# A change to a kernel

A Trainium2 kernel in Tile for eight cores. Each change is traced through the code before it is run; then its result is given, and at the end why.

## The inputs

From the reference program:

~~~python
D_MODEL = 1024
BATCH = 1
SEQ = 512
DEPTH = 2
GRID_W = 64
D_FF = 2816
N_AB = (DEPTH + 1) // 2
N_C = DEPTH // 2
D_POOL = D_MODEL // 2
POOL_WINDOWS = (2, 4, 8, 16)
N_POOL_GROUPS = len(POOL_WINDOWS)
POOL_GROUP = D_POOL // N_POOL_GROUPS
D_SSM = D_MODEL - D_POOL
SSM_GROUP = 16
N_SSM_GROUPS = D_SSM // SSM_GROUP
SSM_STATE = 64
N_HEADS = 16
HEAD_DIM = D_MODEL // N_HEADS
D_ATTN = N_HEADS * HEAD_DIM
MAX_KH = 8
KW = 16
RMS_EPS = 1e-6
DT_MIN = 1e-3
DT_MAX = 1e-1
A_RE_MAX = -1e-4
kernel_name = 'hybrid_pool_s5_natten_macaron'
F32 = jnp.float32
_first_inputs = setup_float32
_narrow_inputs = setup_float32
~~~

The reference program's inputs, by name, type and shape, before any split over the cores:

~~~text
x: bfloat16 [1, 512, 1024]
norm_g: bfloat16 [2, 6, 1024]
ffn_w_gate: bfloat16 [2, 2, 1024, 2816]
ffn_w_up: bfloat16 [2, 2, 1024, 2816]
ffn_w_down: bfloat16 [2, 2, 2816, 1024]
ab_w_in: bfloat16 [1, 1024, 1024]
pool_w: bfloat16 [1, 4, 128, 128]
pool_scale: bfloat16 [1, 512]
ssm_A_re: bfloat16 [1, 2, 32, 64]
ssm_A_im: bfloat16 [1, 2, 32, 64]
ssm_log_dt: bfloat16 [1, 2, 32]
ssm_B_re: bfloat16 [1, 2, 32, 64, 16]
ssm_B_im: bfloat16 [1, 2, 32, 64, 16]
ssm_C_re: bfloat16 [1, 2, 32, 16, 64]
ssm_C_im: bfloat16 [1, 2, 32, 16, 64]
ssm_D: bfloat16 [1, 512]
ssm_w_glu: bfloat16 [1, 512, 512]
ssm_b_glu: bfloat16 [1, 512]
ab_w_out: bfloat16 [1, 1024, 1024]
na_w_qkv: bfloat16 [1, 1024, 3072]
na_rpb: bfloat16 [1, 16, 15, 31]
na_w_out: bfloat16 [1, 1024, 1024]
~~~

## The kernel

This version passes the check below. Parts that the changes do not touch are left out, as marked.

~~~python
import math
import ml_dtypes
import numpy as np
import concourse.bass as bass
from concourse import mybir
BF = mybir.dt.bfloat16
F32 = mybir.dt.float32
I32 = mybir.dt.int32
ALU = mybir.AluOpType
ACTF = mybir.ActivationFunctionType
AX = mybir.AxisListType
RG = [list(range(8))]
EPS = 1e-6
D = 1024
FF = 352
KT = [(0, 128), (128, 128), (256, 96)]
BLOCKS = [(0, [0, 1]), (1, [0, 1, 2]), (2, [1, 2, 3]), (3, [2, 3])]
TWO_PI_HI = 6.28125
TWO_PI_LO = 2.0 * math.pi - 6.28125
_8 = ("core_a", "core_b", "hbm")
def input_shard_spec():
    return {
# ... lines 23 to 38 left out
def _consts():
    ident = np.eye(128, dtype=np.float32)
    rev = ident[::-1]
    masks = []
    for b, ws in BLOCKS:
# ... lines 44 to 54 left out
    iota = np.broadcast_to(np.arange(64, dtype=np.float32), (128, 64))
    small = np.concatenate([ident, rev, iota], axis=1)
    band = np.zeros((4, 128, 4, 512), np.float32)
    for gi, w in enumerate((2, 4, 8, 16)):
        lo = w // 2
        hi = w - 1 - lo
        full = np.zeros((512, 512), np.float32)
        for t in range(512):
            s, e = max(t - lo, 0), min(t + hi + 1, 512)
            full[s:e, t] += 1.0 / (e - s)
            full[t, t] -= 1.0
# ... lines 66 to 68 left out
def kernel(tc, ins, outs):
    nc = tc.nc
    V, S, G, T = nc.vector, nc.scalar, nc.gpsimd, nc.tensor
# ... lines 72 to 77 left out
    with ExitStack() as es:
        W = es.enter_context(tc.sbuf_pool(name="wts", bufs=1))
        P1 = es.enter_context(tc.sbuf_pool(name="per", bufs=1))
        WK = es.enter_context(tc.sbuf_pool(name="wk", bufs=2))
        PS = es.enter_context(tc.psum_pool(name="ps", bufs=1))
        def ps_gu(dt=F32, shape=None):
            return PS.tile(shape or [128, 512], dt, name="gu", tag="gu", bufs=3)
        def ps_dn(dt=F32, shape=None):
            return PS.tile(shape or [128, 512], dt, name="dn", tag="dn", bufs=3)
        def ps_mx(dt=F32, shape=None):
            return PS.tile(shape or [128, 512], dt, name="mx", tag="mx", bufs=2)
        def warm(n, w=512, ps=None):
            b = ps or ps_dn()
            for i in range(n):
                T.matmul(b[:, 0:w], ones[:], busy[:, 0:w], start=True, stop=True)
        dma = nc.sync.dma_start
        flow, gate, marks = [], [None], {}
        SYNC = mybir.DependencyInfo(mybir.DependencyClass.Sync, mybir.DependencyReason.DATA)
        def bulk(**kw):
            d = nc.sync.dma_start(**kw)
            if gate[0]:
                tc.add_manual_dep(d.ins, gate[0].ins.name, SYNC, reason="load pacing")
                gate[0] = None
            if len(flow) >= 2:
                tc.add_manual_dep(d.ins, flow[-2].ins.name, SYNC, reason="load pacing")
            flow.append(d)
# ... lines 104 to 106 left out
        xa = P1.tile([64, 1024], BF, name="xa", tag="s_G1")
        dma(out=xa[:], in_=ins["x"][0])
        sm = P1.tile([128, 320], BF, name="sm")
        nc.scalar.dma_start(out=sm[:], in_=small_d[:])
        ident, rev, iota = sm[:, 0:128], sm[:, 128:256], sm[:, 256:320]
        gn = P1.tile([96, 128], BF, name="gn")
        dma(out=gn[:], in_=ins["norm_g"][:].rearrange("l i (k p) -> (l i k) p", p=128))
        ones = P1.tile([128, 128], BF, name="ones")
        V.memset(ones[:], 1.0)
        busy = P1.tile([128, 512], BF, name="busy")
        G.memset(busy[:], 1.0)
        half = P1.tile([128, 64], BF, name="half")
        V.memset(half[:], 0.5)
        ecst = P1.tile([128, 32], F32, name="ecst")
        V.memset(ecst[:], D * EPS)
        ebc = P1.tile([1, 2, 32], BF, name="ebc")
        EB = [ebc, ebc]
        def eps_bf(e, o):
            G.tensor_copy(o[:, 0], e)
            G.tensor_tensor(o[:, 1], e, o[:, 0], ALU.subtract)
        eps_bf(ecst[0:1], ebc)
        mhalf = P1.tile([128, 1], F32, name="mhalf")
        G.memset(mhalf[:], -0.5)
        pr = P1.tile([32, 128], BF, name="pr")
        V.memset(pr[:], 0.0)
        zz = P1.tile([2, 512], BF, name="zz")
        V.memset(zz[:], 0.0)
        ldt_b = P1.tile([128, 8], BF, name="ldt_b")
        def load_rows():
            for j, nm in ((0, "ssm_A_re"), (8, "ssm_A_im")):
                for hh in range(2):
                    nc.sync.dma_start(out=pr[j:j + 8, 64 * hh:64 * hh + 64], in_=ins[nm][0].rearrange("d g p -> (d g) p"))
            nc.sync.dma_start(out=ldt_b[:], in_=ins["ssm_log_dt"][0].rearrange("d g -> (d g)").partition_broadcast(128))
        wg, wu, wd = [], [], []
        def load_ffn(n, dma=bulk, dma2=None):
            l, i = n // 2, n % 2
            g = W.tile([128, 8, FF], BF, name=f"wg{n}", tag=f"wg{n % 3}")
            u = W.tile([128, 8, FF], BF, name=f"wu{n}", tag=f"wu{n % 3}")
            d = W.tile([128, 3, D], BF, name=f"wd{n}", tag=f"wd{n % 3}")
            gs = ins["ffn_w_gate"][l, i].rearrange("(k p) f -> p k f", p=128)
            us = ins["ffn_w_up"][l, i].rearrange("(k p) f -> p k f", p=128)
            def chunk(k0, k1, dma2=None):
                dma(out=g[:, k0:k1], in_=gs[:, k0:k1])
                (dma2 or dma)(out=u[:, k0:k1], in_=us[:, k0:k1])
            def down(after=None):
                ds_ = ins["ffn_w_down"][l, i]
                xs = [dma(out=d[:, k], in_=ds_[k * 128:k * 128 + 128]) for k in range(2)]
                xs.append(dma(out=d[0:96, 2], in_=ds_[256:352]))
                for x in xs if after else ():
                    tc.add_manual_dep(x.ins, after.ins.name, SYNC, reason="load pacing")
            for k in range(0, 4 if dma2 else 8, 2):
                chunk(k, k + 2, dma2)
            def rest(after):
                x = nc.sync.dma_start(out=g[:, 4:8], in_=gs[:, 4:8])
                tc.add_manual_dep(x.ins, after.ins.name, SYNC, reason="load pacing")
                dma(out=u[:, 4:8], in_=us[:, 4:8])
            if dma2:
                load_rows()
                ld.update(rest=rest, down=down)
            else:
                down()
            wg.append(g), wu.append(u), wd.append(d)
        load_ffn(0, dma, nc.scalar.dma_start)
        bst = P1.tile([128, 8, 16], BF, name="bst")
        cn1 = P1.tile([128, 128], BF, name="cn1")
        pr2 = P1.tile([32, 128], BF, name="pr2")
        V.memset(pr2[:], 0.0)
        brow = P1.tile([128, 512], BF, name="brow")
        wip = W.tile([128, 8, 128], BF, name="wip")
        wz = W.tile([128, 8, 128], BF, name="wz")
        wgr = W.tile([128, 64], BF, name="wgr")
        band = W.tile([128, 4, 512], BF, name="band")
        def load_small():
# ... lines 180 to 183 left out
            dsrc = ins["ssm_D"][0].rearrange("(g h) -> g h", h=16)
            dma(out=pr2[4:8].rearrange("g (t h) -> g t h", h=16), in_=dsrc.unsqueeze(1).to_broadcast([4, 8, 16]))
            dma(out=pr2[8:9, 0:64], in_=ins["pool_scale"][0].unsqueeze(0))
            dma(out=brow[64:65], in_=ins["ssm_b_glu"][0].unsqueeze(0))
            dma(out=wip[:], in_=ins["ab_w_in"][0][:, bass.ds((pid // 2) * 128, 128)].rearrange("(k p) f -> p k f", p=128))
            dma(out=wz[:, :, 64:128], in_=ins["ab_w_in"][0][:, bass.ds(pid * 64 + 512, 64)].rearrange("(k p) f -> p k f", p=128))
# ... lines 190 to 192 left out
        def load_mix0():
            wgl = W.tile([128, 8, 512], BF, name="wgl")
            for r0 in (0, 4):
                bulk(out=wgl[64:128, r0:r0 + 4], in_=ins["ssm_w_glu"][0][r0 * 64:r0 * 64 + 256].rearrange("(r p) n -> p r n", p=64))
            wo0 = W.tile([128, 8, D], BF, name="wo0")
            for r0 in range(0, 8, 2):
                for hh in range(2):
                    o = 512 * hh + r0 * 64
                    bulk(out=wo0[64 * hh:64 * hh + 64, r0:r0 + 2], in_=ins["ab_w_out"][0][o:o + 128].rearrange("(r p) n -> p r n", p=64))
            ld.update(wgl=wgl, wo0=wo0)
        def load_rpb():
            scr = nc.dram_tensor("rpb_scr", [2, 512], BF)
            dma(out=scr[:], in_=zz[:])
            dma(out=scr[:, 16:481], in_=ins["na_rpb"][0].rearrange("h a b -> h (a b)"))
            Tt = [P1.tile([128, 8, 48], BF, name=f"a_T{hh}") for hh in range(2)]
            for hh in range(2):
                base = scr[:]
                for r in range(8):
                    src = bass.AP(base.tensor, base.offset + hh * 512 + r * 31, [[1, 16], [31, 8], [1, 48]])
                    dma(out=Tt[hh][16 * r:16 * r + 16], in_=src)
            ld.update(Tt=Tt)
        def load_mask():
            mask = W.tile([128, 1280], BF, name="mask", tag="wip")
            bulk(out=mask[:], in_=mask_d[:])
            ld.update(mask=mask)
        def load_attn():
            wqkv = W.tile([128, 8, 3, 128], BF, name="wqkv", tag="wgl")
            for j in range(3):
                bulk(out=wqkv[:, :, j], in_=ins["na_w_qkv"][0][:, bass.ds(pid * 128 + 1024 * j, 128)].rearrange("(k p) f -> p k f", p=128))
            ld.update(wqkv=wqkv)
        def load_wo1():
            wo1 = W.tile([128, 8, D], BF, name="wo1")
            for r0 in range(0, 8):
                bulk(out=wo1[:, r0], in_=ins["na_w_out"][0][r0 * 128:r0 * 128 + 128])
            ld.update(wo1=wo1)
        gT = P1.tile([128, 96], F32, name="gT")
        gG = P1.tile([128, 88], F32, name="gG")
        h, AG_, RV, E2, HG = [None] * 2, [None] * 2, [None] * 2, [None] * 2, [None] * 2
        def gb(l, i, src=None):
            c0 = (l * 6 + i) * 8
            return (src or gT)[:, c0:c0 + 8].unsqueeze(2).to_broadcast([128, 8, 32])
        def wk(shape, dt, nm, bufs=2):
            return WK.tile(shape, dt, name=nm, tag=nm, bufs=bufs)
        def bro(y):
            return y[:].unsqueeze(1).to_broadcast([128, 8, 32])
        def rsq(x, w=32, np_=128):
            sfx = "" if w == 32 else str(w)
            y = wk([np_, w], F32, "yy" + sfx, 2)
            t1 = wk([np_, w], F32, "t1" + sfx, 2)
# ... lines 242 to 249 left out
            return o
        def sumsq(sq, ss, e=None):
            if e is not None:
                for j in range(2):
                    T.matmul(ss, ones[0:1], e[0:1, j], start=(j == 0), stop=False)
            for k in range(8):
                T.matmul(ss, ones[:], sq[:, k, :], start=(k == 0 and e is None), stop=(k == 7))
            return ss
        def gather(a, src):
            out = WK.tile([128, 8, 8, 32], BF, name="ag", tag=f"ag{a}", bufs=1)
            o3 = out[:].rearrange("p r k t -> p r (k t)")
            with tc.collective(replica_groups=RG, shared_outs=[o3], sems=1, stream=("g", a)) as cc:
                (sem,) = cc.sems
                inc = cc.remote_dma_broadcast_einops(o3, src[:].rearrange("p k t -> p (k t)"), remote_sem=sem, repeat="R p f -> S p R f")
                cc.wait_inc(sem, inc, acquire=[o3])
            AG_[a] = out
            last_trigger[0] = cc.last_trigger
        def gather_r(a, src, stream="r"):
            out = WK.tile([128, 8, 32], F32, name="rv", tag=f"rv{a}", bufs=1)
            with tc.collective(replica_groups=RG, shared_outs=[out[:]], sems=1, stream=stream) as cc:
                (sem,) = cc.sems
                inc = cc.remote_dma_broadcast_einops(out[:], src, remote_sem=sem, repeat="R p f -> S p R f")
                cc.wait_inc(sem, inc, acquire=[out[:]])
            RV[a] = out
            last_r[0] = cc.last_trigger
        def all_to_all(send, out, stream):
            with tc.collective(replica_groups=RG, shared_outs=[out], sems=1, stream=stream) as cc:
                (sem,) = cc.sems
                inc = cc.remote_dma_broadcast_einops(out, send, remote_sem=sem, rearrange="R p S f -> S p R f")
                cc.wait_inc(sem, inc, acquire=[out])
            last_trigger[0] = cc.last_trigger
        class Chain:
            fast = False
            def __init__(self, a, l, i, nl=None, ni=None, bank=None):
                self.bank = bank
                self.a, self.l, self.i, self.nl, self.ni = a, l, i, nl, ni
                self.e = ecst
                self.f = []
                self.sq = wk([128, 8, 32], BF, "sq", 3)
                self.tG = wk([128, 8, 32], F32, "tG")
                self.tB = wk([128, 8, 32], F32, "tB")
            def take(self, f, k0=0, k1=8):
                ks = slice(k0, k1)
                S.activation(self.sq[:, ks], f, ACTF.Square)
                self.f.append((ks, f))
                if self.ni is not None:
                    V.tensor_tensor(self.tB[:, ks], f, gb(self.l, self.i, gG)[:, ks], ALU.mult)
                if k0 == 0 and k1 < 8:
                    V.tensor_tensor(self.tG[:, ks], f, gb(self.l, self.i)[:, ks], ALU.mult)
                    self.f.pop()
            def one(self):
                self.sum()
                self.one_a1()
                self.one_a2()
                self.one_b()
            def sum(self):
                eb = None
                if self.fast:
                    eb = EB[self.a] if self.e is not ecst else ebc
                self.ss = sumsq(self.sq, self.bank[:, 256:288], eb)
            def one_a1(self):
                x = self.ss
                if not self.fast:
                    x = wk([128, 32], F32, "xx", 4)
                    V.tensor_tensor(x[:], self.ss, self.e[:], ALU.add)
                self.r = bro(rsq(x))
            def one_a2(self):
                a, r = self.a, self.r
                V.tensor_tensor(self.tB[:], self.tB[:], r, ALU.mult)
                hg = WK.tile([128, 8, 32], BF, name="hn", tag=f"hn{a}", bufs=2)
                self.hg = V.tensor_tensor(hg[:], HG[a][:], self.tB[:], ALU.add)
                gather(a, hg)
            def one_b1(self):
                a = self.a
                for ks, f in self.f:
                    V.tensor_tensor(self.tG[:, ks], f, gb(self.l, self.i)[:, ks], ALU.mult)
                V.tensor_tensor(self.tG[:], self.tG[:], self.r, ALU.mult)
                V.tensor_tensor(h[a][:], h[a][:], self.tG[:], ALU.add)
            def one_b(self):
                self.one_b1()
                self.square()
            def square(self):
                self.sq2 = wk([128, 8, 32], BF, "sq", 3)
                S.activation(self.sq2[:], h[self.a][:], ACTF.Square)
            def two(self):
                a = self.a
                ss = sumsq(self.sq2, self.bank[:, 288:320], ebc if self.fast else None)
                if not self.fast:
                    x = wk([128, 32], F32, "xx", 4)
                    V.tensor_scalar(x[:], ss, D * EPS, None, ALU.add)
                    ss = x[:]
                gather_r(a, rsq(ss)[:])
                E2[a] = wk([128, 32], F32, f"e2{a}")
                V.tensor_scalar(E2[a][:], ss, 144.0 * EPS, None, ALU.mult)
                n = self.nl * 6 + self.ni + 2
                if n < 12:
                    HG[a] = WK.tile([128, 8, 32], F32, name="hgf", tag=f"hgf{a}", bufs=1)
                    V.tensor_tensor(HG[a][:], h[a][:], gb(0, n), ALU.mult)
        def make_eb(a):
            EB[a] = wk([1, 2, 32], BF, f"eb{a}")
            eps_bf(E2[a][0:1], EB[a])
        def two64(sq2, ss, n):
            sumsq(sq2, ss)
            x = wk([128, 64], F32, "xx64", 1)
            V.tensor_scalar(x[:], ss, D * EPS, None, ALU.add)
            r = rsq(x, 64)
            for a in range(2):
                gather_r(a, r[:, 32 * a:32 * a + 32], ("r", a))
            for a in range(2):
                E2[a] = wk([128, 32], F32, f"e2{a}")
                V.tensor_scalar(E2[a][:], x[:, 32 * a:32 * a + 32], 144.0 * EPS, None, ALU.mult)
                EB[a] = wk([1, 2, 32], BF, f"eb{a}")
                eps_bf(E2[a][0:1], EB[a])
                if n < 12:
                    HG[a] = WK.tile([128, 8, 32], F32, name="hgf", tag=f"hgf{a}", bufs=1)
                    V.tensor_tensor(HG[a][:], h[a][:], gb(0, n), ALU.mult)
        class Ffn:
            def __init__(self, n, a):
                self.on_dve = (1, 3) if n == 3 else (3,)
                self.n, self.a = n, a
                self.act = WK.tile([128, 3, 256], BF, name="act", tag=f"act{a}", bufs=1)
                self.rec = []
                self.ag = AG_[a]
            def gu_k_outer(self):
                gs = [ps_gu() for _ in KT]
                for ks in (range(0, 4), range(4, 8)):
                    order = [(k, kt) for k in ks for kt in range(3)]
                    if ks[0]:
                        order = [(k, kt) for kt in range(3) for k in ks]
                    for k, kt in order:
                        f0, fn = KT[kt]
                        for j, w in enumerate((wg[self.n], wu[self.n])):
                            T.matmul(gs[kt][0:fn, j * 256:(j + 1) * 256], w[:, k, f0:f0 + fn], self.ag[:, :, k, :], start=(k == 0 and j == 0), stop=(k == 7 and j == 1))
                for kt in range(3):
                    self.glu(kt, gs[kt])
            def gu(self, kt):
                g = self.gu_mm(kt, 0)
                self.gu_mm(kt, 1, g)
                self.glu(kt, g)
            def gu_mm(self, kt, j, gu=None):
                n, ag = self.n, self.ag
                f0, fn = KT[kt]
                gu = gu or ps_gu()
                w = (wg[n], wu[n])[j]
                for k in range(8):
                    T.matmul(gu[0:fn, j * 256:(j + 1) * 256], w[:, k, f0:f0 + fn], ag[:, :, k, :], start=(k == 0), stop=(k == 7))
                return gu
            def glu(self, kt, gu):
                self.glu_a(kt, gu)
                self.glu_b(kt, gu)
            def glu_a(self, kt, gu):
                f0, fn = KT[kt]
                gr = wk([128, 256], BF, "gr", 2)
                V.tensor_tensor(gr[0:fn], gu[0:fn, 0:256], RV[self.a][0:fn].rearrange("p r t -> p (r t)"), ALU.mult)
                self.sg = wk([128, 256], BF, "sg", 2)
                S.activation(self.sg[0:fn], gr[0:fn], ACTF.Silu)
            def glu_b(self, kt, gu):
                f0, fn = KT[kt]
                V.tensor_tensor(self.act[0:fn, kt], self.sg[0:fn], gu[0:fn, 256:512], ALU.mult)
            def dn_mm(self, bank, q, kts):
                for kt in kts:
                    f0, fn = KT[kt]
                    for e in range(2):
                        dt = 2 * q + e
                        T.matmul(bank[:, e * 256:(e + 1) * 256], wd[self.n][0:fn, kt, dt * 128:(dt + 1) * 128], self.act[0:fn, kt], start=(kt == 0 and e == 0), stop=(kt == 2 and e == 1))
            def dn_out(self, bank, q):
                p, o = q // 2, 2 * (q % 2)
                if o == 0:
                    self.send = WK.tile([128, 8, 4, 32], BF, name="send", tag=f"send{p}", bufs=1)
                src = bank[:].rearrange("p (e s t) -> p e s t", e=2, s=8)
                dst = self.send[:, :, o:o + 2, :].rearrange("p s e t -> p e s t")
                if q in self.on_dve:
                    self.sent = V.tensor_copy(dst, src)
                else:
                    self.sent = S.activation(dst, src, ACTF.Copy)
                if o:
                    rec = WK.tile([128, 8, 128], BF, name="rec", tag=f"rec{self.a}{p}", bufs=1)
                    all_to_all(self.send[:].rearrange("p s k t -> p s (k t)"), rec[:], ("a", self.a, p))
                    self.rec.append(rec)
            def dn(self, mid=lambda: None):
                bs = [ps_dn() for _ in range(3)] + [ps_gu()]
                for q in range(4):
                    self.dn_mm(bs[q], q, (0, 1))
                mid()
                for q in range(4):
                    self.dn_mm(bs[q], q, (2,))
                    self.dn_out(bs[q], q)
            def chain(self, l, i, nl=None, ni=None):
                self.c = Chain(self.a, l, i, nl, ni)
                self.c.e = E2[self.a]
                return self.c
            def idsum(self, split=False):
                bank = ps_mx()
                self.c.bank = bank
                fs = [bank[:, 0:256], None]
                for p in range(2):
                    if p and split:
                        fs[1] = ps_mx()
                    dst = fs[1][:, 0:128] if fs[1] is not None else bank[:, p * 128:p * 128 + 128]
                    for r in range(8):
                        T.matmul(dst, ident, self.rec[p][:, r, :], start=(r == 0), stop=(r == 7))
                    if split:
                        self.c.take((bank[:, 0:128] if p == 0 else dst).rearrange("p (k t) -> p k t", t=32), p * 4, p * 4 + 4)
                if not split:
                    self.c.take(bank[:, 0:256].rearrange("p (k t) -> p k t", t=32))
        tcat = {}
        def ssm_pre():
            prp = ps_mx(BF, [128, 32])
            T.transpose(prp[:], pr[:], ident[0:32, 0:32])
            prT = P1.tile([128, 32], F32, name="prT")
            V.tensor_copy(prT[:], prp[:])
            are_b, aim_b = prT[:, 0:8], prT[:, 8:16]
            iof = P1.tile([128, 64], F32, name="iof")
            V.tensor_copy(iof[:], iota)
            yield
            def t8(nm):
                return P1.tile([128, 8], F32, name=nm)
            def TT(*args):
                G.tensor_tensor(*args)
            def TS(*args):
                G.tensor_scalar(*args)
            dt_, ar, th, are = t8("s_dt"), t8("s_ar"), t8("s_th"), t8("s_are")
            S.activation(dt_[:], ldt_b[:], ACTF.Exp)
            mk = P1.tile([128, 9, 8], F32, name="s_mk")
            ak = P1.tile([128, 2, 72], F32, name="s_ak")
            kb = iof[:, 0:9].unsqueeze(2).to_broadcast([128, 9, 8])
            TS(are[:], are_b, -1e-4, None, ALU.min)
            TT(ar[:], are[:], dt_[:], ALU.mult)
            TT(mk[:], ar[:].unsqueeze(1).to_broadcast([128, 9, 8]), kb, ALU.mult)
            S.activation(mk[:], mk[:], ACTF.Exp)
            TT(th[:], aim_b, dt_[:], ALU.mult)
            def wrap(x, shape, parts, TT=TT, TS=TS):
                n = P1.tile(shape, I32, name="wn", tag="wn%d" % shape[-1])
                m = P1.tile(shape, F32, name="wm", tag="r2" if shape[-1] == 512 else "wm%d" % shape[-1])
                TS(n[:], x, 1.0 / (2 * math.pi), None, ALU.mult)
                for c in parts:
                    TS(m[:], n[:], c, None, ALU.mult)
                    TT(x, x, m[:], ALU.subtract)
            wrap(th[:], [128, 8], (TWO_PI_HI, TWO_PI_LO))
            TT(ak[:, 0].rearrange("p (k g) -> p k g", g=8), th[:].unsqueeze(1).to_broadcast([128, 9, 8]), kb, ALU.mult)
            wrap(ak[:, 0], [128, 72], (2 * math.pi,))
            nr, de, q1, q2, fre, fim = (t8("s_n%d" % i) for i in range(6))
            phi = t8("s_phi")
            G.tensor_copy(phi[:], ak[:, 0, 64:72])
            IN = 0.99999
            def sincos(t, TS=TS):
                S.activation(t[:, 1], t[:, 0], ACTF.Sin, scale=0.5)
                S.activation(t[:, 1], t[:, 1], ACTF.Square)
                S.activation(t[:, 0], t[:, 0], ACTF.Sin, scale=IN)
                TS(t[:, 1], t[:, 1], -2.0, 1.0, ALU.mult, ALU.add)
# ... lines 500 to 505 left out
            d0 = P1.tile([128, 8, 64], F32, name="s_d0")
            S.activation(d0[:], mk[:, 8].unsqueeze(2).to_broadcast([128, 8, 64]), ACTF.Copy)
            G.memset(d0[:, :, 0:1], 0.0)
            sel1 = P1.tile([128, 4, 240], BF, name="sel1")
            sel2 = P1.tile([128, 8, 176], BF, name="sel2")
            yield
            tab = P1.tile([128, 2, 512], F32, name="s_tab")
            V.tensor_tensor(tab[:, 0].rearrange("p (g c) -> p g c", c=64), phi[:].unsqueeze(2).to_broadcast([128, 8, 64]),
                            iof[:].unsqueeze(1).to_broadcast([128, 8, 64]), ALU.mult)
            wrap(tab[:, 0], [128, 512], (2 * math.pi,), V.tensor_tensor, V.tensor_scalar)
            L = P1.tile([128, 2, 9, 8], F32, name="s_L")
# ... lines 517 to 528 left out
            bsw = P1.tile([128, 8, 16], BF, name="bsw")
            S.activation(bsw[0:64], bst[64:128], ACTF.Copy, scale=-1.0)
            S.activation(bsw[64:128], bst[0:64], ACTF.Copy)
            bb1 = P1.tile([128, 8, 16], F32, name="s_bb1")
            bb2 = P1.tile([128, 8, 16], F32, name="s_bb2")
            tt = P1.tile([128, 8, 16], F32, name="s_tt")
            freb = fre[:].unsqueeze(2).to_broadcast([128, 8, 16])
            fimb = fim[:].unsqueeze(2).to_broadcast([128, 8, 16])
            TT(bb1[:], bst[:], freb, ALU.mult)
            TT(tt[:], bsw[:], fimb, ALU.mult)
# ... lines 539 to 542 left out
            Ca = P1.tile([128, 8, 16], BF, name="s_Ca")
            Cb = P1.tile([128, 8, 16], BF, name="s_Cb")
            sh = [128, 4, 8, 16]
            u1 = WK.tile(sh, F32, name="u1", tag="u1", bufs=1)
            u2 = P1.tile(sh, F32, name="u2", tag="u2")
            def lam(x, lo, reverse, gs):
                v = x[:, lo:lo + 8, gs]
                if reverse:
                    v = v[:, ::-1]
                return v.rearrange("p k g -> p g k").unsqueeze(3).to_broadcast(sh)
            def bc(x, gs):
                return x[:, gs].unsqueeze(2).to_broadcast(sh)
            brev, bm1, bm2 = [], [], []
            for d in range(2):
                gs = slice(4 * d, 4 * d + 4)
                B = P1.tile([128, 4, 15, 16], BF, name=f"s_Br{d}")
                j0 = 0 if d == 0 else 7
                G.memset(B[:, :, 8:15] if d == 0 else B[:, :, 0:7], 0.0)
                TT(u1[:], bc(bb1, gs), lam(Lre, 0, d == 0, gs), ALU.mult)
                TT(u2[:], bc(bb2, gs), lam(Lim, 0, d == 0, gs), ALU.mult)
                TT(B[:, :, j0:j0 + 8], u1[:], u2[:], ALU.add)
                brev.append(B)
            G.memset(sel1[:], 0.0)
            G.tensor_copy(sel1[:, :, 112:128], ident[:, 64:128].rearrange("p (g h) -> p g h", h=16))
            G.memset(sel2[:], 0.0)
            G.tensor_copy(sel2[:, :, 112:128], ident.rearrange("p (t h) -> p t h", h=16))
            cps = ps_mx(F32, [128, 2, 128])
            T.matmul(cps[:, 0, :], cn1[:], ident, start=True, stop=True)
            T.matmul(cps[0:64, 1, :], cn1[:, 64:128], ident, start=True, stop=True)
            T.matmul(cps[64:128, 1, :], cn1[:, 0:64], ident, start=True, stop=True)
            V.tensor_copy(Ca[0:64], cps[0:64, 0].rearrange("p (g h) -> p g h", h=16))
            V.tensor_scalar(Ca[64:128], cps[64:128, 0].rearrange("p (g h) -> p g h", h=16), -1.0, None, ALU.mult)
            V.tensor_scalar(Cb[:], cps[:, 1].rearrange("p (g h) -> p g h", h=16), -1.0, None, ALU.mult)
            G1 = P1.tile([128, 8, 8, 16], BF, name="s_G1")
            G2 = P1.tile([128, 8, 8, 16], BF, name="s_G2")
            v1 = P1.tile(sh, F32, name="v1", tag="r1")
            v2 = P1.tile(sh, F32, name="v2", tag="r2")
            def g_one(E, out, A_, B_, op, d, t1, t2, part=2):
                gs = slice(4 * d, 4 * d + 4)
                if part == 1:
                    return E.tensor_tensor(out[:, gs], t1[:], t2[:], op)
                E.tensor_tensor(t1[:], bc(A_, gs), lam(Lre, 1, d == 1, gs), ALU.mult)
                E.tensor_tensor(t2[:], bc(B_, gs), lam(Lim, 1, d == 1, gs), ALU.mult)
                if part:
                    E.tensor_tensor(out[:, gs], t1[:], t2[:], op)
            g1f = lambda d, part=2: g_one(G, G1, Ca, Cb, ALU.add, d, u1, u2, part)
            g2f = lambda E, d: g_one(E, G2, Cb, Ca, ALU.subtract, d, *((u1, u2) if E is G else (v1, v2)))
            tcat.update(g1f=g1f, g2f=g2f, sel1=sel1)
            yield
            tpw = ps_mx(BF, [128, 8, 128])
            for k in range(8):
                T.transpose(tpw[:, k, :], wip[:, k, :], ident)
            wipT = P1.tile([128, 8, 128], BF, name="wipT", tag="r1")
            S.activation(wipT[:], tpw[:], ACTF.Copy)
            yield
            wps = ps_mx()
            for k in range(8):
                T.matmul(wps[:, k * 64:(k + 1) * 64], wipT[:, k, :], wgr[:], start=True, stop=True)
            S.activation(wz[:, :, 0:64], wps[:].rearrange("p (k d) -> p k d", k=8), ACTF.Copy)
            prp = ps_mx(BF, [128, 32])
            T.transpose(prp[:], pr2[:], ident[0:32, 0:32])
            prU = P1.tile([128, 32], F32, name="prU")
            V.tensor_copy(prU[:], prp[:])
# ... lines 606 to 608 left out
            for d, B in enumerate(brev):
                j0 = 0 if d == 0 else 7
                tp = ps_gu(BF, [128, 4, 128])
                for g in range(4):
                    T.transpose(tp[:, g, :], B[:, g, j0:j0 + 8].rearrange("p k h -> p (k h)"), ident)
                tps.append(tp)
            M = P1.tile([128, 4, 128], BF, name="s_M")
            mp = ps_gu(F32, [128, 4, 128])
# ... lines 617 to 620 left out
            for d, tp in enumerate(tps):
                b1 = P1.tile([128, 4, 128], BF, name=f"s_bm1{d}")
                b2 = P1.tile([128, 4, 128], BF, name=f"s_bm2{d}")
                S.activation(b1[:], tp[:], ACTF.Copy)
                S.activation(b2[:, :, 0:64], tp[:, :, 64:128], ACTF.Copy)
                S.activation(b2[:, :, 64:128], tp[:, :, 0:64], ACTF.Copy, scale=-1.0)
                bm1.append(b1), bm2.append(b2)
            yield
            for g in range(4):
                V.scalar_tensor_tensor(M[:, g], ident, drf[:, g:g + 1], mp[:, g], ALU.mult, ALU.add)
            sincos(tab, V.tensor_scalar)
            tcat.update(sel1=sel1, sel2=sel2, psf=psf, tab=tab, d0=d0, bm1=bm1, bm2=bm2, G1=G1, G2=G2, M=M)
            yield
        zt = P1.tile([128, 8, 2, 32], BF, name="zt")
        zmark = [None]
        def zproj(a):
            zp = ps_dn()
            for k in range(8):
                T.matmul(zp[:, 0:256], wz[:, k, :], AG_[a][:, :, k, :], start=(k == 0), stop=(k == 7))
            zmark[0] = V.tensor_tensor(zt[:, :, a, :], zp[:, 0:256].rearrange("p (r t) -> p r t", r=8), RV[a][:], ALU.mult)
        us = P1.tile([128, 4, 64], BF, name="us", tag="us")
        def up_half(a):
            up = ps_dn()
            zc = zt[:, :, a, :].rearrange("p r (c t) -> p t r c", t=8)
            for g in range(4):
                for t in range(8):
                    T.matmul(up[:, g * 32:(g + 1) * 32], tcat["sel1"][:, g, 112 - 16 * t:240 - 16 * t], zc[:, t], start=(t == 0), stop=(t == 7))
            V.tensor_copy(us[:].rearrange("p g (r a c) -> p g r a c", r=8, a=2)[:, :, :, a], up[:, 0:128].rearrange("p (g r c) -> p g r c", g=4, r=8))
        def mixer0():
# ... lines 650 to 653 left out
            for d in range(2):
                xp, xs = ps_gu(), ps_dn()
                for g in range(4):
                    col = slice(g * 64, (g + 1) * 64)
                    rhs = us[:, g, :] if d == 0 else us[:, g, ::-1]
                    T.matmul(xp[:, col], c["bm1"][d][:, g, :], rhs, start=True, stop=True)
                    T.matmul(xs[:, col], c["bm2"][d][:, g, :], rhs, start=True, stop=True)
                xps.append((xp, xs))
            tq = ps_mx(BF, [128, 4, 128])
            for j in range(4):
                T.transpose(tq[:, j, :], zf[:, j * 128:(j + 1) * 128], ident)
            qT = P1.tile([128, 4, 128], BF, name="qT")
            S.activation(qT[:], tq[:], ACTF.Copy)
            yp = ps_gu()
            for g in range(4):
                T.matmul(yp[:, g * 64:g * 64 + 64], c["M"][:, g, :], us[:, g, :], start=(g == 0), stop=False)
            pp = ps_mx()
            for j in range(4):
                T.matmul(pp[:], qT[:, j, :], band[:, j, :], start=(j == 0), stop=(j == 3))
            yg = P1.tile([128, 512], BF, name="yg")
            S.activation(yg[0:64], pp[0:64], ACTF.Copy, scale=c["psf"])
            warm(1)
            r1 = P1.tile([128, 512], F32, name="r1", tag="r1")
            r2 = P1.tile([128, 512], F32, name="r2", tag="r2")
            p1 = P1.tile([128, 8, 64], BF, name="p1", tag="p1")
            p2 = P1.tile([128, 8, 64], BF, name="p2", tag="p2")
            for d in range(2):
# ... lines 681 to 690 left out
                E = G if d == 0 else V
                E.tensor_tensor(p2[:, gd].rearrange("p g c -> p (g c)"), r2[:, co], stab, ALU.mult)
                V.tensor_tensor(p1[:, gd].rearrange("p g c -> p (g c)"), r2[:, co], ctab, ALU.mult)
                for g in range(4):
                    o = g * 64
                    for G_, p_ in ((c["G1"], p1), (c["G2"], p2)):
                        w_ = G_[:, 4 * d + g].rearrange("p t h -> p (t h)")
                        last = d == 1 and g == 3 and p_ is p2
                        if d == 0:
                            T.matmul(yp[:, o + 1:o + 64], w_, p_[:, g, 0:63], start=False, stop=last)
                        else:
                            T.matmul(yp[:, o:o + 63], w_, p_[:, 4 + g, 0:63][:, ::-1], start=False, stop=last)
            ye = P1.tile([128, 4, 64], BF, name="ye")
            S.activation(ye[:].rearrange("p g c -> p (g c)"), yp[:, 0:256], ACTF.Gelu_apprx_tanh)
            yv = yg[64:128].rearrange("p (c t) -> p t c", t=8)
            for e in range(2):
# ... lines 707 to 711 left out
                if e == 0:
                    S.activation(yv[:, 0:4], src, ACTF.Copy, scale=0.5)
                else:
                    V.tensor_scalar(yv[:, 4:8], src, 0.5, None, ALU.mult)
            yr = P1.tile([128, 8, 64], BF, name="yr")
# ... lines 717 to 719 left out
            for m in range(4):
                T.matmul(gl[:, m * 64:(m + 1) * 64], brow[64:65, m * 128:(m + 1) * 128], half[64:65], start=True, stop=False)
                for r in range(8):
                    T.matmul(gl[:, m * 64:(m + 1) * 64], ld["wgl"][64:128, r, m * 128:(m + 1) * 128], yr[64:128, r, :], start=False, stop=(r == 7))
            warm(3)
            tg = P1.tile([128, 4, 2, 64], BF, name="tg", tag="tg")
            yh = [P1.tile([128, 8, 32], BF, name=f"yh{a}", tag=("zt", "qT")[a]) for a in range(2)]
# ... lines 727 to 730 left out
            for a in range(2):
                for e in range(2):
                    S.activation(tg[64:128, :, e, 32 * a:32 * a + 32], glv[64 * e:64 * e + 64, :, a], ACTF.Tanh)
                for e in range(2):
                    V.scalar_tensor_tensor(yh[a][64:128].rearrange("p (m e) t -> p m e t", e=2)[:, :, e], tg[64:128, :, e, 32 * a:32 * a + 32], 1.0, yv[:, :, e, a], ALU.add, ALU.mult)
            return yh
        def post_mixer(w, src, l):
# ... lines 738 to 741 left out
            def proj(a, d0, d1):
                for dt in range(d0, d1):
                    for r in range(8):
                        T.matmul(mps[a][:, dt * 32:(dt + 1) * 32], w[:, r, dt * 128:(dt + 1) * 128], src(r, a), start=(r == 0), stop=(r == 7))
            cs[0].fast = cs[1].fast = True
            fb = ps_gu()
            f1 = mps[1][:, 0:256].rearrange("p (k t) -> p k t", t=32)
            proj(0, 0, 8)
            cs[0].take(mps[0][:, 0:256].rearrange("p (k t) -> p k t", t=32))
            if l == 0:
                proj(1, 0, 1)
            else:
                warm(1, 512, fb)
            cs[0].sum()
# ... lines 756 to 758 left out
            if l == 0:
# ... lines 760 to 763 left out
                warm(5, 512, fb)
            else:
                warm(4, 512, fb)
                proj(1, 0, 8)
# ... lines 768 to 773 left out
            cs[1].one_a2()
            cs[0].fast = cs[1].fast = False
            return cs
        acat = {}
        acat["tm"] = []
        def attn_mask(hh):
            m = P1.tile([128, 10, 8, 16], BF, name=f"a_m{hh}", tag="s_tab" if hh == 0 else "wn512")
            nb = 0
            for b, ws in BLOCKS:
                n = len(ws)
                lo = 16 * (ws[0] - b + 1)
                G.tensor_tensor(m[:, nb:nb + n], ld["Tt"][hh][:, :, lo:lo + 16 * n].rearrange("p i (w k) -> p w i k", k=16),
                                ld["mask"][:, nb * 128:(nb + n) * 128].rearrange("p (w i k) -> p w i k", w=n, i=8), ALU.add)
                nb += n
            acat["tm"].append(m)
        def attn_zero():
            qz = [P1.tile([128, 4, 8, 16], BF, name=f"a_q{i}", tag=f"s_bm1{i}") for i in range(2)]
            vz = [P1.tile([128, 4, 128], BF, name=f"a_v{i}", tag=f"s_bm2{i}") for i in range(2)]
            for t in qz + vz:
                G.memset(t[:], 0.0)
            acat.update(qz=qz, vz=vz)
        kT = P1.tile([128, 2, 4, 8, 16], BF, name="a_k", tag="zt2")
        def qkv_mm(a, mid=lambda: None):
            ag = AG_[a]
            qk = ps_gu()
            for j in range(2):
                for k in range(8):
                    T.matmul(qk[:, j * 256:(j + 1) * 256], ld["wqkv"][:, k, j], ag[:, :, k, :], start=(k == 0), stop=(k == 7))
            mid()
            vp = ps_gu()
            for k in range(8):
                T.matmul(vp[:, 0:256], ld["wqkv"][:, k, 2], ag[:, :, k, :], start=(k == 0), stop=(k == 7))
            return qk, vp
        def qkv(a, mm=None):
# ... lines 808 to 812 left out
            for w in range(2):
                zmark[0] = V.tensor_tensor(kT[:, :, 2 * a + w], v4[:, :, w], rv[:, w].unsqueeze(1).to_broadcast([128, 2, 8, 16]), ALU.mult)
            vt = wk([128, 2, 8, 16], BF, "a_vt")
            V.tensor_tensor(vt[:].rearrange("p w r c -> p r w c"), vp[:, 0:256].rearrange("p (r w c) -> p r w c", r=8, w=2), RV[a][:].rearrange("p r (w c) -> p r w c", w=2), ALU.mult)
# ... lines 817 to 819 left out
            def turn_v():
                vq = ps_mx(BF, [128, 2, 128])
                for w in range(2):
                    T.transpose(vq[:, w, :], vt[:, w].rearrange("p r c -> p (r c)"), ident)
                for hh in range(2):
                    hs = slice(64 * hh, 64 * hh + 64)
                    S.activation(vz[hh][:, 2 * a:2 * a + 2, hs], vq[:, :, hs], ACTF.Copy)
            return turn_v
        def attention():
            qz, vz, tm = acat["qz"], acat["vz"], acat["tm"]
            os_ = [P1.tile([128, 8, 32], BF, name=f"a_os{a}", tag=("yg", "zt")[a]) for a in range(2)]
            orv = [P1.tile([128, 8, 32], BF, name=f"a_or{a}", tag=("yr", "qT")[a]) for a in range(2)]
# ... lines 832 to 837 left out
            def score(i):
                b, ws, nb, hh = items[i]
                n = len(ws)
                sp = ps_gu()
                T.matmul(sp[:, 0:n * 128], rev, tm[hh][:, nb:nb + n].rearrange("p w i k -> p (w i k)"), start=True, stop=False)
                T.matmul(sp[:, 0:n * 128], qz[hh][:, b].rearrange("p r c -> p (r c)"), kT[:, 1, ws[0]:ws[0] + n].rearrange("p w r c -> p (w r c)"), start=False, stop=True)
                mx = wk([128, 1], F32, "a_mx", 3)
                V.tensor_reduce(mx[:], sp[:, 0:n * 128], AX.X, ALU.max, negate=True)
                st[i].update(sp=sp, mx=mx)
            def expo(i):
                n = len(items[i][1])
                pe = wk([128, 384], BF, "a_p", 3)
                sm_ = wk([128, 1], F32, "a_s", 3)
                S.activation(pe[:, 0:n * 128], st[i]["sp"][:, 0:n * 128], ACTF.Exp, bias=st[i]["mx"][:], accum_out=sm_[:])
                st[i].update(pe=pe, sm=sm_)
            def diag(i):
                V.reciprocal(st[i]["sm"][:], st[i]["sm"][:])
                st[i]["dg"] = wk([128, 128], BF, "a_d", 3)
                V.tensor_scalar(st[i]["dg"][:], ident, st[i]["sm"][:], None, ALU.mult)
            def flip(i):
                n = len(items[i][1])
                tp = ps_dn()
                for j in range(n):
                    T.matmul(tp[:, j * 128:(j + 1) * 128], st[i]["pe"][:, j * 128:(j + 1) * 128], st[i]["dg"][:], start=True, stop=True)
                pt = wk([128, 384], BF, "a_pt", 3)
                S.activation(pt[:, 0:n * 128], tp[:, 0:n * 128], ACTF.Copy)
                st[i]["pt"] = pt
            def value(i):
                b, ws, nb, hh = items[i]
                n = len(ws)
                if hh == 0:
                    ops[b] = ps_mx() if b else ps_dn()
                op = ops[b]
                for j in range(n):
# ... lines 872 to 906 left out
        def start():
            xps = ps_gu(BF, [128, 8, 64])
            for k in range(8):
                T.transpose(xps[:, k, :], xa[:, k * 128:(k + 1) * 128], ident[0:64, 0:64])
            gps = ps_mx(BF, [128, 96])
            T.transpose(gps[:], gn[:], ident[0:96, 0:96])
            V.tensor_scalar(gT[:], gps[:], 12.0, None, ALU.mult)
            warm(3)
            hg = []
            for a in range(2):
                t = WK.tile([128, 8, 32], BF, name="hn", tag=f"hn{a}", bufs=2)
# ... lines 918 to 920 left out
            for a in range(2):
                h[a] = P1.tile([128, 8, 32], F32, name=f"h{a}")
# ... lines 923 to 928 left out
            sq2 = P1.tile([128, 8, 64], BF, name="sq64b", tag="p2")
# ... lines 930 to 940 left out
        def weave(f, kt, c):
            c.ffn.idsum()
            g = f.gu_mm(kt, 0)
            c.sum()
            f.gu_mm(kt, 1, g)
            c.one_a1()
            f.glu_a(kt, g)
            c.one_a2()
            f.glu_b(kt, g)
            c.one_b()
        def ffn_pair(n, post, pending=None, mid=lambda j: None, c2=None):
# ... lines 952 to 958 left out
            elif c2:
# ... lines 960 to 963 left out
                c2[1].two()
            else:
                f0.gu(0)
                weave(f0, 1, pending)
# ... lines 968 to 973 left out
            if n in (1, 2):
                with tc.issue_after(last_trigger[0].ins):
                    attn_mask(0) if n == 1 else attn_zero()
            f1 = Ffn(n, 1)
            f1.gu(0)
            weave(f1, 1, c0)
            mid(1)
            f1.gu(2)
            f1.dn(c0.two)
            if n == 1:
                with tc.issue_after(last_trigger[0].ins):
                    attn_mask(1)
            c1 = f1.chain(*post)
            c1.ffn = f1
            marks[n] = f0.sent, f1.sent
            return c0, c1
        def hold(pieces, ins):
            for i in pieces:
                tc.add_manual_dep(flow[i].ins, ins.ins.name, SYNC, reason="load pacing")
        def table(fn):
            d = wk([1, 1], F32, "dum", 2)
            S.activation(d[:], ecst[0:1, 0:1], fn)
        def finish_pending(c):
            c.ffn.idsum(split=True)
            c.one()
            if c.ni is not None:
                c.two()
        ov = outs[0][0].rearrange("(r a t) d -> a t r d", r=8, a=2)
        class Last:
            def __init__(self, ffn, l, i):
                self.ffn, self.a, self.l, self.i = ffn, ffn.a, l, i
                self.e = E2[ffn.a]
            def pre(self):
                hh = h[self.a]
                self.hi = wk([128, 8, 32], BF, "sq", 3)
                self.lo = P1.tile([128, 8, 32], BF, name="hlo", tag=f"p{self.a + 1}")
                S.activation(self.hi[:], hh[:], ACTF.Copy)
                V.tensor_tensor(self.lo[:], hh[:], self.hi[:], ALU.subtract)
                e32 = wk([128, 4, 32], F32, "e32", 1)
                V.scalar_tensor_tensor(e32[:], self.e[:].unsqueeze(1).to_broadcast([128, 4, 32]), 9.0 / 64.0, ident.rearrange("p (j t) -> p j t", j=4), ALU.mult, ALU.mult)
                self.et = wk([128, 1], F32, "et", 2)
                V.tensor_reduce(self.et[:], e32[:].rearrange("p j t -> p (j t)"), AX.X, ALU.add)
            def turn_h(self):
                self.hT = P1.tile([128, 256], F32, name="hT", tag="s_tab" if self.a == 0 else "r1")
                ps = ps_mx()
                for k in range(8):
                    o = ps[32 * (k // 2):32 * (k // 2) + 32, (k % 2) * 128:(k % 2 + 1) * 128]
                    T.matmul(o, self.hi[:, k, :], ident, start=True, stop=False)
                    T.matmul(o, self.lo[:, k, :], ident, start=False, stop=True)
                S.activation(self.hT[:], ps[:, 0:256], ACTF.Copy)
            def take(self, f, k0=0, k1=8):
                ks = slice(k0, k1)
                if k0 == 0:
                    self.sq = wk([128, 8, 32], BF, "sq", 3)
                    self.tg = P1.tile([128, 8, 32], BF, name="tgl", tag="us")
                S.activation(self.sq[:, ks], f, ACTF.Square)
                V.tensor_tensor(self.tg[:, ks], f, gb(self.l, self.i)[:, ks], ALU.mult)
            def turn(self):
                ss = self.bank[:, 256:258]
                tp = ps_gu()
                for q in range(2):
                    for j in range(4):
                        for k in range(4 * q, 4 * q + 4):
                            T.matmul(ss[32 * j:32 * j + 32, q:q + 1], self.sq[:, k, :], ones[:, 0:1], start=(k == 4 * q), stop=(k == 4 * q + 3))
                    for k in range(4 * q, 4 * q + 4):
                        T.matmul(tp[32 * (k // 2):32 * (k // 2) + 32, (k % 2) * 128:(k % 2 + 1) * 128], self.tg[:, k, :], ident, start=True, stop=True)
                x = wk([128, 1], F32, "xl", 2)
                V.scalar_tensor_tensor(x[:], ss[:, 0:1], 9.0 / 64.0, self.et[:], ALU.mult, ALU.add)
                V.scalar_tensor_tensor(x[:], ss[:, 1:2], 9.0 / 64.0, x[:], ALU.mult, ALU.add)
                r = wk([128, 1], F32, "rl", 2)
                G.tensor_tensor(r[:], x[:], mhalf[:], ALU.pow)
                self.fo = WK.tile([128, 256], BF, name="fo", tag=f"u{self.a + 1}", bufs=1)
                V.scalar_tensor_tensor(self.fo[:], tp[:, 0:256], r[:], self.hT[:], ALU.mult, ALU.add)
            def send(self):
                a = self.a
                fin = W.tile([128, 8, 256], BF, name=f"fin{a}", tag=f"wo{a}")
                for ps in ([slice(0, 128)], [slice(0, 64), slice(64, 128)])[a]:
                    with tc.collective(replica_groups=RG, shared_outs=[fin[ps]], sems=1, stream=("r" if ps.start else "g", a)) as cc:
                        (sem,) = cc.sems
                        inc = cc.remote_dma_broadcast_einops(fin[ps], self.fo[ps], remote_sem=sem, repeat="R p f -> S p R f")
                        cc.wait_inc(sem, inc, acquire=[fin[ps]])
                    if a == 0:
                        self.fin = fin
                        return
                    for j in range(ps.start // 32, ps.stop // 32):
                        dma(out=ov[a][:, :, j * 256:(j + 1) * 256], in_=fin[32 * j:32 * j + 32])
        def ffn_last(n, c2):
            f0 = Ffn(n, 0)
            f0.gu(0)
            c2[1].one_b()
            f0.gu(1)
            f0.gu(2)
            c2[1].two()
            f1 = Ffn(n, 1)
            f0.c = l0 = Last(f0, 1, 5)
            f1.c = l1 = Last(f1, 1, 5)
            l0.pre()
            l1.pre()
            def mid():
                l0.turn_h()
                l1.turn_h()
            f0.dn(mid)
            f1.gu(0)
            f1.gu(1)
            f0.idsum()
            g = f1.gu_mm(2, 0)
            l0.turn()
            f1.gu_mm(2, 1, g)
            f1.glu(2, g)
            l0.send()
            f1.dn()
            for j in range(4):
                d = dma(out=ov[0][:, :, j * 256:(j + 1) * 256], in_=l0.fin[32 * j:32 * j + 32])
                if j == 0:
                    tc.add_manual_dep(d.ins, f1.sent.ins.name, SYNC, reason="store after the exchange")
            warm(3)
            f1.idsum(split=True)
            l1.turn()
            l1.send()
        ENG = {mybir.EngineType.PE, mybir.EngineType.DVE, mybir.EngineType.Activation}
        with tc.manual_schedule(engines=ENG):
            sp_ = ssm_pre()
            start()
            next(sp_)
            table(ACTF.Silu)
            def mid0(j):
                next(sp_)
                if j == 1:
                    with tc.issue_after(last_trigger[0].ins):
                        tcat["g1f"](0, 0)
            c0, c1 = ffn_pair(0, (0, 1, 0, 2), mid=mid0)
            with tc.issue_after(last_trigger[0].ins):
                tcat["g1f"](0, 1)
                tcat["g1f"](1)
            hold((11,), marks[0][1])
            next(sp_)
            zproj(0)
            c1.ffn.idsum(split=True)
            c1.fast = True
            c1.one()
            up_half(0)
            with tc.issue_after(last_trigger[0].ins):
                tcat["g2f"](G, 1)
            next(sp_)
            warm(3)
            c1.two()
            with tc.issue_after(last_r[0].ins):
                tcat["g2f"](G, 0)
            next(sp_)
# ... lines 1123 to 1142 left out
            qkv(0)()
            c1.ffn.idsum(split=True)
            c1.fast = True
            c1.sum()
            c1.one_a1()
# ... lines 1148 to 1163 left out
~~~

## The check

Each version is built for the chip and then run in the instruction-level simulator with its race detector on. The run must end, and the outputs must be finite and agree with the reference within bounds. A version can fail by a data race, a semaphore race, a deadlock, NaN or inf, wrong values, a read of memory that it has not written, or a refusal by the build. The simulator fills memory that was never written with NaN and refuses most reads of bytes that still belong to an earlier tile. Tile gives a tile its slot at its first write; tiles of one tag take their slots in the order in which the code first writes them, while other ready work may be reordered; a deadlock over slots is found when the kernel is built.

## Change 1, to the kernel above

~~~diff
--- before.py
+++ after.py
@@ -1016,10 +1016,10 @@
             def turn_h(self):
                 self.hT = P1.tile([128, 256], F32, name="hT", tag="s_tab" if self.a == 0 else "r1")
                 ps = ps_mx()
-                for k in range(8):
-                    o = ps[32 * (k // 2):32 * (k // 2) + 32, (k % 2) * 128:(k % 2 + 1) * 128]
-                    T.matmul(o, self.hi[:, k, :], ident, start=True, stop=False)
-                    T.matmul(o, self.lo[:, k, :], ident, start=False, stop=True)
+                for e in range(2):
+                    o = ps[:, e * 128:(e + 1) * 128]
+                    T.matmul(o, self.hi[:, e::2, :], ident, start=True, stop=False)
+                    T.matmul(o, self.lo[:, e::2, :], ident, start=False, stop=True)
                 S.activation(self.hT[:], ps[:, 0:256], ACTF.Copy)
             def take(self, f, k0=0, k1=8):
                 ks = slice(k0, k1)
@@ -1032,11 +1032,10 @@
                 ss = self.bank[:, 256:258]
                 tp = ps_gu()
                 for q in range(2):
-                    for j in range(4):
-                        for k in range(4 * q, 4 * q + 4):
-                            T.matmul(ss[32 * j:32 * j + 32, q:q + 1], self.sq[:, k, :], ones[:, 0:1], start=(k == 4 * q), stop=(k == 4 * q + 3))
                     for k in range(4 * q, 4 * q + 4):
-                        T.matmul(tp[32 * (k // 2):32 * (k // 2) + 32, (k % 2) * 128:(k % 2 + 1) * 128], self.tg[:, k, :], ident, start=True, stop=True)
+                        T.matmul(ss[:, q:q + 1], self.sq[:, k, :].unsqueeze(1).to_broadcast([128, 4, 32]), ones[:, 0:1], start=(k == 4 * q), stop=(k == 4 * q + 3))
+                    for e in range(2):
+                        T.matmul(tp[64 * q:64 * q + 64, e * 128:(e + 1) * 128], self.tg[:, 4 * q + e:4 * q + 4:2, :], ident, start=True, stop=True)
                 x = wk([128, 1], F32, "xl", 2)
                 V.scalar_tensor_tensor(x[:], ss[:, 0:1], 9.0 / 64.0, self.et[:], ALU.mult, ALU.add)
                 V.scalar_tensor_tensor(x[:], ss[:, 1:2], 9.0 / 64.0, x[:], ALU.mult, ALU.add)
@@ -1071,9 +1070,9 @@
             l1.pre()
             def mid():
                 l0.turn_h()
-                l1.turn_h()
             f0.dn(mid)
             f1.gu(0)
+            l1.turn_h()
             f1.gu(1)
             f0.idsum()
             g = f1.gu_mm(2, 0)
~~~

### Trace

1. The hunks in order.
 - `turn_h`: sixteen matmuls with 32 stationary columns become four with 128 columns. The stationary operands are `self.hi[:, e::2, :]` and `self.lo[:, e::2, :]`, and the output is `ps[:, e * 128:(e + 1) * 128]` in an `mx` bank.
 - `turn`, first part: the `ss` column sums lose their `j` loop. The stationary operand becomes `self.sq[:, k, :]` broadcast to [128, 4, 32], and the output is `ss[:, q:q + 1]` in `self.bank`.
 - `turn`, second part: `tp` is filled by two matmuls per `q`, each with 64 stationary columns, into `tp[64 * q:64 * q + 64, ...]` in a `gu` bank.
 - `ffn_last`: `l1.turn_h()` moves out of `mid` to after `f1.gu(0)`. No tag, shape or semaphore is declared anew.

2. Does `turn_h` put each value at its old address? The old code for k wrote rows 32*(k//2)+t and columns (k%2)*128+j with `hi[j, k, t]`.
 - In the new code, `hi[:, 0::2, :]` picks k = 0, 2, 4, 6, so stationary column 32*i+t is k=2i, and output row 32*i+t equals 32*(k//2)+t.
 - For e=1, k = 1, 3, 5, 7 goes to the same rows, in columns 128 to 255. For k=5, i=2: rows 64..95, columns 128..255, as before.
 - The output is [128, 128] against 4*32 = 128 stationary columns. The map is identical.

3. Do the flags still accumulate hi and lo?
 - At e=0 the `start=True` matmul clears the bits of the whole bank on all four quadrants and overwrites columns 0..127. The lo matmul has `start=False`, finds those bits set and adds.
 - At e=1 the start clears the whole bank's bits again. The Trainium skill on PSUM states that only bits are cleared and bytes not written keep their data, and e=0 has already had its last addition.
 - The pairs are never interleaved, so the sums hold. `S.activation(self.hT[:], ps[:, 0:256], ...)` reads 256 columns, all of them written on 128 partitions.

4. `ss` by hand.
 - For q=0, k runs 0..3, with start at k=0 and stop at k=3. Stationary column 32*j+t holds `sq[:, k, t]` for every j, since the unsqueezed dimension has step 0.
 - Output row 32*j+t is therefore the sum over 128 partitions and four k of `sq[p, k, t]`, which is what each of the four old j groups gave.
 - For q=1, k runs 4..7 into column 1, with start at k=4. That start clears the bank's bits, and column 0 is already complete.
 - The two `scalar_tensor_tensor` lines read `ss[:, 0:1]` and `ss[:, 1:2]`, both fully written.

5. Can clearing `self.bank` harm the identity sums in the same bank? `idsum` sets `self.c.bank = bank` and finishes the `bank[:, 0:256]` groups (or `bank[:, 0:128]` with `split=True`) before `turn` is called. Later reads see data, not bits. The readers on ScalarE and VectorE in `take` touch the same bank in which TensorE writes `ss`. Both accesses are to one PSUM tile, and the framework serializes any same-bank pair of two engines within a tensor, so no collision is left open.

6. `tp` by hand.
 - q=0, e=0: slice 0:4:2 gives k=0, 2, and rows 0..63 in columns 0..127. Old: k=0 at rows 0..31 and k=2 at rows 32..63. These agree.
 - q=0, e=1: slice 1:4:2 gives k=1, 3, columns 128..255.
 - q=1, e=1: slice 5:8:2 gives k=5, 7, rows 64..127. Old: 32*(5//2)=64 and 32*(7//2)=96. These agree.
 - Each output has 64 rows, equal to 2*32. Its start partition is 0 or 64, among the 0/32/64/96 that the skill page on TensorE allows. Nothing accumulates here, so each start is harmless.

7. Are the new operands legal for TensorE?
 - `hi`, `lo`, `sq` and `tg` are bf16 in SBUF, at 128 partitions, with dim 0 stepping a partition. The later dims are element steps: 64 and 1 for `hi`, `lo` and `tg`, 0 and 1 for `sq`. The skill page on SBUF says an operand is a start address plus step/count pairs along the partition, and these patterns fit that.
 - Stationary columns number at most 128. The moving operand is `ident` (128 columns) or `ones[:, 0:1]`.
 - Remaining question: does the builder take a stationary operand with two free dims that do not merge? Printed moving operands such as `self.ag[:, :, k, :]` go in with two unmerged free dims against a flat output. Every printed stationary operand is flat or flattened. The fast weight load described for 128 non-fp32 weights speaks of 32-column chunks and one column step. Here each block of 32 is contiguous and the distance between blocks is 64 or 0. The Trainium skill does not say whether such a pattern is refused. This stays a residual risk and is no established fault.

8. The moved `l1.turn_h()`: who holds the operand slots?
 - `l0.pre()` and `l1.pre()` write hi0 and hi1 in tag `sq` (3 buffers) before `f0.dn(mid)`. The next `sq` tile is l0's in `f0.idsum()`, and it is still after the moved call.
 - The fourth, l1's, falls on hi0's slot, whose last readers are in `l0.turn_h()` far earlier.
 - `lo` of l1 lies in tag `p2`, with no later printed writer. `hT` of l1 lies in `r1`, whose earlier tiles belong to the mixer. Its reader is `l1.turn()`, at the very end.

9. PSUM slots.
 - The `mx` order remains l0's `ps`, l1's `ps`, then the bank of `f0.idsum()`. With two slots, the bank reuses l0's slot, freed by l0's `hT` copy, emitted in `mid`.
 - l1's `ps` takes the slot freed by an older tile. `c2[1].two()` precedes it in the text as before; the part that makes `c2` is in left-out lines.
 - The `gu` order remains `bs[3]`, gu(0), gu(1), gu(2), tp: no `gu` tile comes from `turn_h`.

10. Could the move form a wait cycle under the ordered engines? TensorE does gu(0), then l1's transposes, then gu(1). ScalarE does gu(0)'s Silu, then l1's `hT` copy, then gu(1)'s Silu. Each copy waits on earlier TensorE work, and those transposes wait only on `pre()` outputs and an old `mx` slot. The order is consistent on both engines. `mid` keeps `l0.turn_h()`, so `dn` loses only filler between its two rounds. `dn_mm` for kt=2 still depends on `self.act` through tracked writes. No explicit wait sat in the moved call.

11. Weighing. All three rewritten maps agree element for element, bits are cleared only over finished groups, and the slot order is unchanged. The riskiest new access is the step-0 stationary `self.sq[:, k, :].unsqueeze(1).to_broadcast([128, 4, 32])`. Its values are closed by step 4 and its pattern by the operand form in step 7. If anything fails, a build refusal of that operand is the likeliest. The forecast is a pass.

Verdict before the run: it passes the check (chance of passing: 80 in 100).

### Result

The version was refused by the build.

~~~text
AssertionError: matmul: the stationary operand (lhsT) lowers to [[256, 128], [64, 4], [1, 32]], which must be a [K, M] pattern with exactly one free dimension (got 3 dims including the partition dim); slice or rearrange lhsT so its free dims merge (the compiler back end: "RHS AP can only have one free dimension")
~~~

## Trying a fix

The message refuses a stationary operand with steps [64, 4], [1, 32] after the partition pair [256, 128]. In `turn_h`, `self.hi[:, e::2, :]` gives exactly that: every second 32-element block of 8*32 = 256 elements, so the free dims cannot merge into 128 columns. Step 7 left this open. The same slip stands in `self.lo[:, e::2, :]`, in `self.tg[:, 4 * q + e:4 * q + 4:2, :]` ([64, 2], [1, 32]) and in the `self.sq` broadcast ([0, 4], [1, 32]). A repair can put the wanted columns side by side in SBUF. Doing so where these tiles are written keeps the wide matmuls. Block k goes to 4*(k%2)+k//2 for `hi`, `lo` and `tg`, and the squares are written four times. The wider tile takes tag `r2`, whose 512 fp32 elements are 2048 bytes, as are 8*4*32 bf16.

~~~diff
--- before.py
+++ after.py
@@ -1008,6 +1008,8 @@
                 self.hi = wk([128, 8, 32], BF, "sq", 3)
                 self.lo = P1.tile([128, 8, 32], BF, name="hlo", tag=f"p{self.a + 1}")
-                S.activation(self.hi[:], hh[:], ACTF.Copy)
-                V.tensor_tensor(self.lo[:], hh[:], self.hi[:], ALU.subtract)
+                hv = hh[:].rearrange("p (i e) t -> p e i t", e=2)
+                hi = self.hi[:].rearrange("p (e i) t -> p e i t", e=2)
+                S.activation(hi, hv, ACTF.Copy)
+                V.tensor_tensor(self.lo[:].rearrange("p (e i) t -> p e i t", e=2), hv, hi, ALU.subtract)
                 e32 = wk([128, 4, 32], F32, "e32", 1)
                 V.scalar_tensor_tensor(e32[:], self.e[:].unsqueeze(1).to_broadcast([128, 4, 32]), 9.0 / 64.0, ident.rearrange("p (j t) -> p j t", j=4), ALU.mult, ALU.mult)
@@ -1019,14 +1021,15 @@
                 for e in range(2):
                     o = ps[:, e * 128:(e + 1) * 128]
-                    T.matmul(o, self.hi[:, e::2, :], ident, start=True, stop=False)
-                    T.matmul(o, self.lo[:, e::2, :], ident, start=False, stop=True)
+                    T.matmul(o, self.hi[:, 4 * e:4 * e + 4].rearrange("p i t -> p (i t)"), ident, start=True, stop=False)
+                    T.matmul(o, self.lo[:, 4 * e:4 * e + 4].rearrange("p i t -> p (i t)"), ident, start=False, stop=True)
                 S.activation(self.hT[:], ps[:, 0:256], ACTF.Copy)
             def take(self, f, k0=0, k1=8):
                 ks = slice(k0, k1)
                 if k0 == 0:
-                    self.sq = wk([128, 8, 32], BF, "sq", 3)
+                    self.sq = P1.tile([128, 8, 4, 32], BF, name="sql", tag="r2")
                     self.tg = P1.tile([128, 8, 32], BF, name="tgl", tag="us")
-                S.activation(self.sq[:, ks], f, ACTF.Square)
-                V.tensor_tensor(self.tg[:, ks], f, gb(self.l, self.i)[:, ks], ALU.mult)
+                S.activation(self.sq[:, ks], f.unsqueeze(2).to_broadcast([128, k1 - k0, 4, 32]), ACTF.Square)
+                for e in range(2):
+                    V.tensor_tensor(self.tg[:, 4 * e + k0 // 2:4 * e + k1 // 2], f[:, e::2], gb(self.l, self.i)[:, k0 + e:k1:2], ALU.mult)
             def turn(self):
                 ss = self.bank[:, 256:258]
@@ -1034,7 +1037,7 @@
                 for q in range(2):
                     for k in range(4 * q, 4 * q + 4):
-                        T.matmul(ss[:, q:q + 1], self.sq[:, k, :].unsqueeze(1).to_broadcast([128, 4, 32]), ones[:, 0:1], start=(k == 4 * q), stop=(k == 4 * q + 3))
+                        T.matmul(ss[:, q:q + 1], self.sq[:, k].rearrange("p j t -> p (j t)"), ones[:, 0:1], start=(k == 4 * q), stop=(k == 4 * q + 3))
                     for e in range(2):
-                        T.matmul(tp[64 * q:64 * q + 64, e * 128:(e + 1) * 128], self.tg[:, 4 * q + e:4 * q + 4:2, :], ident, start=True, stop=True)
+                        T.matmul(tp[64 * q:64 * q + 64, e * 128:(e + 1) * 128], self.tg[:, 4 * e + 2 * q:4 * e + 2 * q + 2].rearrange("p i t -> p (i t)"), ident, start=True, stop=True)
                 x = wk([128, 1], F32, "xl", 2)
                 V.scalar_tensor_tensor(x[:], ss[:, 0:1], 9.0 / 64.0, self.et[:], ALU.mult, ALU.add)
~~~

All four stationary forms become one contiguous run of 128 or 64 elements, and each output row keeps its value: block 4*e+i holds k=2*i+e. The writers use at most three free dims, as printed instructions already do. The new risk is tag `r2`: its slot must have no reader left after `ffn_last`, which is likely but rests partly on left-out lines. The second square tile waits only for `l0.turn()`, earlier on TensorE. No SBUF is added. A pass is expected. Chance of passing: 84 in 100.

The patched version passed the check.

The run confirms that one free dim per stationary operand satisfies the build, and that tag `r2` can hold the wider squares, which the forecast had left partly to left-out lines. The forecast placed that condition wrongly: no earlier tile of `r2` may still have a reader to come when l0's squares are first written, which is inside `ffn_last`. The patch cures the fault and keeps the wide matmuls. It gives up a rotating `sq` tile for one slot, so l1's squares wait for `l0.turn()`, and writes each square four times. No run tested a hunk alone, and the patched version was not run on a chip.

## Why change 1 failed

The rule comes from the message: after the partition dim, the stationary operand of a plain matmul (no `perf_mode=DoubleRow`) must lower to exactly one free dim. Two free dims merge when the outer step equals the inner count times the inner step, here 32 × 1 = 32.

The lines before the change kept to it: `self.hi[:, k, :]`, `self.lo[:, k, :]`, `self.sq[:, k, :]` and `self.tg[:, k, :]` are each one contiguous run of 32.

On a chip. The build refuses this version, so no program exists and nothing reaches a chip.

The trace in hindsight. Step 7 went wrong. It asked the right question, whether a stationary operand may have "two free dims that do not merge", and then kept it as "a residual risk". It took the general operand form of step/count pairs as a permission for the stationary side, and it compared with the moving operand `self.ag[:, :, k, :]`, to which the rule for lhsT does not apply.

The printed code pointed the other way: stationary operands are single runs or are flattened first, as in `w_ = G_[:, 4 * d + g].rearrange("p t h -> p (t h)")` and `qz[hh][:, b].rearrange("p r c -> p (r c)")`. Step 7 noted this and drew nothing from it.

Step 11 named the `self.sq` broadcast as the likeliest refusal, but the outer step of 64 with count 4 in the message belongs to the strided slices in `turn_h`. Step 11 also held the broadcast's pattern closed "by the operand form in step 7", which is false: its [0, 4], [1, 32] does not merge either, so the same rule refuses it. The address maps of steps 2, 4 and 6 hold; the patched version passed with the same rows and columns.

To carry over. When a change merges several matmuls by slicing or broadcasting the stationary operand, write that operand as step/count pairs and check that everything after the partition dim merges into one: outer step equal to inner count times inner step. If it does not, the blocks can be laid side by side where the tile is written. A multi-dim moving operand in the same kernel shows nothing about the stationary one.
